# A change to a kernel

A Trainium2 kernel in raw Bass. Each change is traced through the code before it is run; then its result is given, and at the end why.

## The inputs

From the reference program:

~~~python
D_MODEL = 1024
BATCH = 1
SEQ = 1024
DEPTH = 1
SB_HEADS = 8
SB_HEAD_DIM = 64
SB_WIDTH = SB_HEADS * SB_HEAD_DIM
SB_BLOCK = 128
ML_HEADS = 4
ML_HEAD_DIM = 128
ML_WIDTH = ML_HEADS * ML_HEAD_DIM
ML_CHUNK = 64
CONV_WIDTH = 4
PEER_HEADS = 8
PEER_N_KEYS = 128
PEER_N_EXPERTS = PEER_N_KEYS * PEER_N_KEYS
PEER_QUERY_DIM = 256
PEER_HALF = PEER_QUERY_DIM // 2
PEER_TOPK = 16
PEER_TOKEN_BLOCK = 128
RMS_EPS = 1e-6
O_SB = 3 * SB_WIDTH
O_MLQK = O_SB + 2 * ML_WIDTH
O_MLV = O_MLQK + ML_WIDTH
O_MLO = O_MLV + ML_WIDTH
O_MLIF = O_MLO + 2 * ML_HEADS
IN_COLS = O_MLIF + 2 * D_MODEL
kernel_name = 'hybrid_sba_mlstm_peer'
_drawn_inputs = setup_inputs
def setup_inputs(seed: int = 0) -> dict:
    key = jax.random.key(seed)
    ks = jax.random.split(key, 18)
    f32 = jnp.float32
    nrm = lambda k, shape: jax.random.normal(k, shape, f32)
    return {
        'x': nrm(ks[0], (BATCH, SEQ, D_MODEL)),
        'norm_mix_w': 1.0 + 0.02 * nrm(ks[1], (DEPTH, D_MODEL)),
        'w_in': nrm(ks[2], (DEPTH, D_MODEL, IN_COLS)) * D_MODEL ** -0.5,
        'conv_w': nrm(ks[3], (DEPTH, CONV_WIDTH, 2 * ML_WIDTH)) * CONV_WIDTH ** -0.5,
        'conv_b': 0.02 * nrm(ks[4], (DEPTH, 2 * ML_WIDTH)),
        'b_igate': 0.1 * nrm(ks[5], (DEPTH, ML_HEADS)),
        'b_fgate': 3.0 + 3.0 * jax.random.uniform(ks[6], (DEPTH, ML_HEADS), f32),
        'mlstm_norm_w': 1.0 + 0.02 * nrm(ks[7], (DEPTH, ML_WIDTH)),
        'w_branch_sb': nrm(ks[8], (DEPTH, SB_WIDTH, D_MODEL)) * SB_WIDTH ** -0.5,
        'w_branch_ml': nrm(ks[9], (DEPTH, ML_WIDTH, D_MODEL)) * ML_WIDTH ** -0.5,
        'w_out': nrm(ks[10], (DEPTH, D_MODEL, D_MODEL)) * D_MODEL ** -0.5,
        'norm_ffn_w': 1.0 + 0.02 * nrm(ks[11], (DEPTH, D_MODEL)),
        'peer_w_query': nrm(ks[12], (DEPTH, D_MODEL, PEER_HEADS * PEER_QUERY_DIM)) * D_MODEL ** -0.5,
        'peer_keys1': nrm(ks[13], (DEPTH, PEER_HEADS, PEER_N_KEYS, PEER_HALF)) * PEER_HALF ** -0.5,
        'peer_keys2': nrm(ks[14], (DEPTH, PEER_HEADS, PEER_N_KEYS, PEER_HALF)) * PEER_HALF ** -0.5,
        'peer_u': nrm(ks[15], (DEPTH, PEER_N_EXPERTS, D_MODEL)) * D_MODEL ** -0.5,
        'peer_v': 0.5 * nrm(ks[16], (DEPTH, PEER_N_EXPERTS, D_MODEL)),
        'norm_final_w': 1.0 + 0.02 * nrm(ks[17], (D_MODEL,)),
    }
def setup_inputs(seed=0):
    import zlib
    import numpy as np
    out = dict(_drawn_inputs(seed))
    spreads = {}
    factors = {'conv_b': 3.329, 'b_igate': 8.0, 'mlstm_norm_w': 3.095, 'norm_final_w': 2.878}
    for name, (base, spread) in spreads.items():
        noise = np.random.default_rng([zlib.crc32(name.encode()), seed]).standard_normal(out[name].shape)
        drawn = base * np.exp(spread * noise) if base else spread * noise
        out[name] = __import__('jax').numpy.asarray(drawn.astype(out[name].dtype))
    for name, factor in factors.items():
        out[name] = (out[name] * factor).astype(out[name].dtype)
    return out
~~~

## The kernel

This version passes the check below. Parts that the changes do not touch are left out, as marked.

~~~python
import itertools
from contextlib import ExitStack
import numpy as np
import concourse.bass as bass
from concourse import mybir
F32 = mybir.dt.float32
I32 = mybir.dt.int32
U32 = mybir.dt.uint32
ALU = mybir.AluOpType
ACT = mybir.ActivationFunctionType
AX = mybir.AxisListType
P = 128
T = 1024
D = 1024
KD = D // P
TT = T // P
NCH = 512
# ... lines 18 to 22 left out
PH, NKEYS, TOPK = 8, 128, 16
NSEL = PH * TOPK
QT = 2 * PH
# ... lines 26 to 31 left out
NT = 2
N = NT * P
NB = TT // NT
# ... lines 35 to 49 left out
def build(nc, xT, x, vecs, w_feat, w_if, w_tok, w_merge, w_out, w_query, keysT, uv, rows, out):
    ctx = ExitStack()
    with ctx:
        def sem(name):
            return ctx.enter_context(nc.semaphore(name))
        def sb(name, shape, dt=F32):
            return ctx.enter_context(nc.sbuf_tensor(name, shape, dt))
# ... lines 57 to 61 left out
        ident = sb("ident", [P, P])
# ... lines 63 to 69 left out
        vals_sb = sb("vals_sb", [P, TT, SB_HEADS * SB_DIM])
        cmat = sb("cmat", [P, ML_HEADS, ML_DIM + 1])
        nvec = sb("nvec", [P, ML_HEADS, 36])
        tails = sb("tails", [P, N_CONV, CONV - 1])
        mcol = sb("mcol", [ML_HEADS, NB + 1])
# ... lines 75 to 80 stand in the diff
        A_MLK = A_MLQ + 4 * N
        A_MLV = A_MLK + 4 * N
        A_MG = A_MLV + 4 * N
        A_EXT = A_MG + KD * N
        A_REM = A_MLQ
# ... lines 86 to 100 left out
        mgT = cut(A_MG, KD * N).rearrange("p (k t) -> p k t", k=KD)
        hnT = mgT
# ... lines 103 to 125 left out
        HR = 3
        PP = NSEL // 2
        HP = P // 2
        rowsb = sb("rowsb", [P, RS, 2 * D])
        def early_out(n):
            return rowsb[:, 3 + n // 2, n % 2 * D:(n % 2 + 1) * D]
        def early_query(n):
            return rowsb[:, RS - 1, n * D:(n + 1) * D]
# ... lines 134 to 142 left out
        wide = sc[:, :, :].rearrange("p q k -> p (q k)")
        odd = sb("odd", [P, QT * NKEYS])[:, :]
# ... lines 145 to 156 left out
        hnrow = sb("hnrow", [P, HR, D])
        fnorm = sb("fnorm", [P, D])
        acc7 = sb("acc7", [P, D])
        zrow = hnrow[:, (TT + 1) % HR, :]
# ... lines 161 to 169 left out
        def hrow(b, t):
            if b == 0:
                return keys_sb[:, :, (NT + t) * N:(NT + t + 1) * N]
            if (b, t) in H_VALS:
                return vals_sb[:, TT - 2:TT, :].rearrange("p t (a c) -> p (t a) c", c=HQ)
# ... lines 175 to 180 stand in the diff
        def sc_tile(i):
            flat = odd if i % NT == 1 else wide
            return (flat.rearrange("p (q k) -> p q k", k=NKEYS), flat.rearrange("p (h c) -> p h c", h=PH),
                    flat.rearrange("p (n a) -> p n a", a=TOPK))
        X = ps("mixp", [P, 4, NCH])
        yacc = ps("yacc", [P, 2, D])
        def B(n):
            return X[:, n, :] if n < 4 else yacc[:, n // 2 - 2, n % 2 * NCH:(n % 2 + 1) * NCH]
        consts_set, vec_loaded, wif_loaded = sem("consts_set"), sem("vec_loaded"), sem("wif_loaded")
        N_CONST = 17
        x_done = [sem(f"x_done{b}") for b in range(8)]
# ... lines 192 to 197 stand in the diff
        th_ready, rem_ready, wts_ready = sem("th_ready"), sem("rem_ready"), sem("wts_ready")
        neg_ready, ln_ready, m_ready, em_ready, exp_step = (sem(n) for n in (
            "neg_ready", "ln_ready", "m_ready", "em_ready", "exp_step"))
        conv_done, silu_th, qk_ready = sem("conv_done"), sem("silu_th"), sem("qk_ready")
        ex_ready, vw_ready, c_ready = sem("ex_ready"), sem("vw_ready"), sem("c_ready")
        q_ready, qs_ready, rinv_ready, yml_ready = sem("q_ready"), sem("qs_ready"), sem("rinv_ready"), sem("yml_ready")
        kept, mgs_ready, mg_ready = sem("kept"), sem("mgs_ready"), sem("mg_ready")
        xrow_loaded, nrow_loaded = [sem(f"xrow_loaded{t}") for t in range(NT)], sem("nrow_loaded")
        ssq_ready, std_ready, hn_ready = sem("ssq_ready"), sem("std_ready"), sem("hn_ready")
        h_stored = [sem(f"h_stored{i}") for i in range(TT)]
        kT_loaded = [sem(f"kT_loaded{u}") for u in range(2)]
        mix_step, act_step = sem("mix_step"), sem("act_step")
        io_set, first_ready = sem("io_set"), sem("first_ready")
        k_step, experts_ready, gexp_done, gate_step = (sem(n) for n in ("k_step", "experts_ready", "gexp_done", "gate_step"))
        row_loaded = [sem(f"row_loaded{s}") for s in range(RS)]
        h7_loaded, f7_loaded = sem("h7_loaded"), sem("f7_loaded")
        dot_done, gelu_done, wg_done, diag_done, v_done = (sem(n) for n in (
            "dot_done", "gelu_done", "wg_done", "diag_done", "v_done"))
        z7_ready, half_ready = sem("z7_ready"), sem("half_ready")
        y7_part, far_ready, sum7_ready = sem("y7_part"), sem("far_ready"), sem("sum7_ready")
        y7_ready, ss7_ready, std7_ready, rs7_ready, o7_ready, o7_stored = (sem(n) for n in (
# ... lines 219 to 239 left out
        taken, done = [0] * 8, [0] * 8
        def put(key, bank, signals=1):
            place[key] = (bank, taken[bank], done[bank], signals)
            taken[bank] += 1
            done[bank] += signals
        for b in range(NB):
# ... lines 246 to 260 left out
            put(("if", b, 0), 0)
            put(("acol", b), 0)
            for n in range(N_CONV):
                put(("mlqk", b, n), 1 + n % 3)
            put(("mlv", b, 0), 0, 0)
            put(("mlv", b, 1), 3, 4)
            for h in range(ML_HEADS):
                put(("mw", b, h), 1)
                put(("s", b, h), 0)
                put(("nd", b, h), 1, 2)
                if b < NB - 1:
                    put(("kc", b, h), 0, 2)
            for k, (name, n) in enumerate(BULK):
                put((name, b, n), 3 if name == "bsb" else 4 if b == 0 and k % 2 == 1 else 2)
            put(("rb", b, 0), 0)
            put(("rb", b, 1), 1)
# ... lines 277 to 286 stand in the diff
                    put(("sc0", 0), 5)
                    put(("q0", 1), 6, 2)
                    put(("qry", 0, 0, 1), 1, 2)
                else:
                    for f in range(2):
                        put(("qry", b, g, f), 2 * (g % 2) + f, 4 * f)
                for t in range(NT):
                    put(("sc", b, g, t), 2 * (g % 2) + t)
        def bank(key):
            return place[key][0]
        def ready(eng, key, part=None):
            q = place[key]
            eng.wait_ge(x_done[q[0]], q[2] + (q[3] if part is None else part))
        def emptied(eng, key):
            eng.wait_ge(x_taken[place[key][0]], place[key][1] + 1)
        def vacant(eng, key):
            if place[key][1] > 0:
                eng.wait_ge(x_taken[place[key][0]], place[key][1])
# ... lines 305 to 319 left out
        N_MIX, N_OUT, N_HN, N_QRY = len(BULK) + 5, KD + 1, 3, len(QRY) + 3
# ... lines 321 to 359 left out
        N_FIRST = N_NORM + N_PROJ1 + N_PROJ2 + N_MIX + 1
        TOP_EACH, BLOCK_END = 9, 44
# ... lines 362 to 408 left out
        N_HEAD = N_FIRST + 4
        N_REST = N_QRY - 5
        for s in range(N_REST):
            steps[s][0] = 1
        for b in range(1, NB):
            lo = N_REST - 3 if b == 1 else NT * (b - 1) * PP - PP + BLOCK_END
# ... lines 415 to 426 left out
        with nc.Block() as block:
            @block.sync
            def _(sp):
# ... lines 430 to 432 left out
                def load_unit(g):
# ... lines 434 to 461 left out
                    else:
                        k0, g0 = 2 * (k % 4), k // 4
                        ins = sp.dma_start(two, w_query[:, k0:k0 + 2, g0 * NCH:(g0 + 1) * NCH])
                    ins.then_inc(w_loaded[u], 16)
                def refill(b, unit):
                    g = RING_AT[b, unit] + WR
                    if g < len(RING):
                        key, part = unit_key(b, unit)
                        ready(sp, key, part)
                        load_unit(g)
                def mix(b):
                    if b == 0:
                        for t in range(NT):
                            sp.dma_start(xr[:, t, :], x[t * P:(t + 1) * P, :]).then_inc(x_loaded[t], 16)
                        sp.dma_start(vec[:, :], vecs).then_inc(vec_loaded, 16)
                        sp.dma_start(xn, xT.rearrange("(k p) t -> p k t", p=P)[:, :, 0:N]).then_inc(xT_loaded, 16)
                        for n in range(WR):
                            load_unit(n)
# ... lines 480 to 485 stand in the diff
                    for k in range(N_PROJ1):
                        if k < len(PROJ1):
                            refill(b, PROJ1[k])
                        yield
# ... lines 490 to 495 left out
                    for k in range(N_MIX):
# ... lines 497 to 500 left out
                        if b == 0 and 4 <= k < 4 + KD:
                            sp.dma_start(early_out(k - 4), w_out[:, k - 4, :]).then_inc(outw_loaded, 16)
                        if b == 0 and 4 + KD <= k < 6 + KD:
                            n = k - 4 - KD
                            sp.dma_start(early_query(n).rearrange("p (n c) -> p n c", n=4), head_query(n)).then_inc(firstq_loaded, 16)
# ... lines 506 to 519 left out
                later = [mix(b) for b in range(NB)]
# ... lines 521 to 526 left out
                sp.wait_ge(o7_ready, TT)
                sp.dma_start(out[(TT - 1) * P:TT * P, 0:NCH], zrow[:, 0:NCH]).then_inc(o7_stored, 16)
                sp.wait_ge(half_ready, 1)
                sp.dma_start(out[(TT - 1) * P:TT * P, NCH:D], zrow[:, NCH:D]).then_inc(o7_stored, 16)
                sp.wait_ge(o7_stored, (TT + 1) * 16)
            @block.tensor
            def _(pe):
# ... lines 534 to 538 left out
                def full(b, unit, at, src):
                    w = weights(b, unit)
                    key, part = unit_key(b, unit)
# ... lines 542 to 548 left out
                    last.then_inc(x_done[bank(key)], 1)
                def by_token(b, unit):
                    name, n = unit
                    w = weights(b, unit)
                    for t in range(NT):
                        key = (name, b, t)
                        if n == 0:
                            vacant(pe, key)
                        for c in range(2):
                            last = pe.matmul(B(bank(key)), xn[:, 2 * n + c, t * P:(t + 1) * P],
                                             w[:, c * NCH:(c + 1) * NCH], start=n == 0 and c == 0, stop=n == 3 and c == 1)
                    last.then_inc(x_done[bank(key)], 1)
                def query(b, unit):
                    g, m = divmod(unit[1], 4)
                    w = weights(b, unit)
                    for f in range(4):
                        key = ("qry", b, g, f // 2)
                        at = f % 2 * N
                        if m == 0 and f % 2 == 0:
                            vacant(pe, key)
                        for c in range(2):
                            last = pe.matmul(B(bank(key))[:, at:at + N], w[:, c * NCH + f * P:c * NCH + (f + 1) * P],
# ... lines 571 to 587 stand in the diff
                        key = ("hT", b, t, c)
                        vacant(pe, key)
                        for j in range(4):
# ... lines 591 to 610 stand in the diff
                    key = ("qry", 0, 0, 1)
                    if m == 0:
                        vacant(pe, key)
                    for f in range(2):
                        for c in range(4):
                            last = pe.matmul(B(bank(key))[:, f * N:(f + 1) * N], w[:, (2 * c + f) * P:(2 * c + f + 1) * P],
                                             hnT[:, 4 * m + c, :], start=m == 0 and c == 0 and f == 0,
                                             stop=m == 1 and c == 3 and f == 1)
                    last.then_inc(x_done[bank(key)], 1)
                def output(b, unit):
# ... lines 621 to 629 left out
                    last.then_inc(x_done[bank(key)], 1)
                def branch(b, unit, src):
                    w = weights(b, unit)
                    key, part = unit_key(b, unit)
# ... lines 634 to 639 left out
                    last.then_inc(x_done[bank(key)], 1)
                def mix(b):
                    t0 = NT * b
                    for k in range(N_NORM):
# ... lines 644 to 650 left out
                        elif k == 1:
                            for c in range(4):
# ... lines 653 to 658 left out
                                last.then_inc(x_done[c], 1)
# ... lines 660 to 670 left out
                    def logits(v, g):
                        hp, il = queries[v]
                        n = min(NCH, (t0 + il + 1) * P - g * NCH)
                        for h in range(2):
# ... lines 675 to 677 left out
                            pe.matmul(B(at)[:, 0:n], sbq[own, hp, il * P:(il + 1) * P],
                                      keys_sb[own, hp, g * NCH:g * NCH + n], start=True, stop=True).then_inc(x_done[at], 1)
# ... lines 680 to 746 left out
                    for k in range(N_MIX):
# ... lines 748 to 753 left out
                        if h < ML_HEADS and s == 0:
# ... lines 755 to 758 left out
                            last.then_inc(x_done[1], 1)
                            vacant(pe, ("s", b, h))
                            pe.matmul(X[:, 0, 0:N], mlk[:, h, 0:P], mlq[:, h, :], start=True, stop=True)
                            pe.matmul(X[:, 0, N:N + P], mlk[:, h, P:N], mlq[:, h, P:N], start=True,
                                      stop=True).then_inc(x_done[0], 1)
                        if h < ML_HEADS and s == 2:
# ... lines 765 to 772 left out
                            pe.matmul(X[:, 1, P:N], vtok(h, 1), ex[:, N:N + P], start=False, stop=True).then_inc(x_done[1], 1)
                            if b < NB - 1:
# ... lines 775 to 777 left out
                                last.then_inc(x_done[0], 1)
# ... lines 779 to 784 left out
                        if h < ML_HEADS and s == 3:
# ... lines 786 to 789 left out
                            pe.matmul(X[0:36, 1, 0:N], pick[:, 4 - h:40 - h], sqb, start=True, stop=True).then_inc(x_done[1], 1)
                            if b < NB - 1:
# ... lines 792 to 794 left out
                                last.then_inc(x_done[0], 1)
                        if k == AT_ROWS + 2:
                            pe.wait_ge(rinv_ready, b + 1)
                            for r in range(2):
                                vacant(pe, ("rb", b, r))
                                for f in range(2):
                                    last = pe.matmul(X[:, r, f * N:(f + 1) * N], sel[:, 2 * r + f, :], arow, start=True, stop=True)
                                last.then_inc(x_done[r], 1)
                        if AT_BML <= k < AT_BML + 4:
                            if k == AT_BML:
                                pe.wait_ge(yml_ready, (b + 1) * ML_HEADS)
                            branch(b, BRML[k - AT_BML], mlq)
                        yield
# ... lines 808 to 819 stand in the diff
                        at = bank(("sc0", 0))
                        for f in range(2):
                            last = pe.matmul(B(at)[:, f * P:(f + 1) * P], qT[:, f, 0:P], kTc[:, 0, f * P:(f + 1) * P],
# ... lines 823 to 832 stand in the diff
                            pe.wait_ge(mg_ready, KD * b + k + 1)
                            output(b, OUTP[k])
                        yield
                    for k in range(N_HN if b > 0 else 0):
                        if k == 1:
                            for t in range(NT):
                                turn_rows(b, t)
                        yield
                    for k in range(2 if b == 0 else 0, N_QRY):
                        if k == 0:
                            for t in range(NT):
                                for c in range(2):
                                    emptied(pe, ("hT", b, t, c))
# ... lines 846 to 850 left out
                        if k >= 4 and k % 4 == 0:
# ... lines 852 to 859 left out
                            for t in range(NT):
# ... lines 861 to 865 left out
                                last.then_inc(x_done[bank(key)], 1)
                        yield
                def add_rows(i, p):
                    if (i, p) == (0, 0):
                        for n in range(4, 8):
                            pe.wait_ge(x_taken[n], taken[n])
# ... lines 872 to 895 left out
                later = [mix(b) for b in range(NB)]
# ... lines 897 to 965 left out
            def _(act):
                marks = [0]
                def mark(ins):
                    ins.then_inc(act_step, 1)
                    marks[0] += 1
                def settle():
                    act.wait_ge(act_step, marks[0])
                def keep(key, to, src, fn=ACT.Copy, **kw):
                    ready(act, key)
                    act.activation(to, src, fn, **kw).then_inc(x_taken[bank(key)], 1)
# ... lines 976 to 988 left out
                def mix(b):
                    t0 = NT * b
                    for k in range(N_NORM):
# ... lines 992 to 998 left out
                        if k == 2:
# ... lines 1000 to 1004 left out
                            for c in range(KD if b > 0 else 0):
                                key = ("xt", b, c // 2)
                                ready(act, key)
                                ins = act.activation(xn[:, c, :], B(bank(key))[:, c % 2 * N:(c % 2 + 1) * N], ACT.Copy,
                                                     scale=vec[:, V_NORM1 + c:V_NORM1 + c + 1])
# ... lines 1010 to 1052 left out
                    def proj2(k):
# ... lines 1054 to 1064 left out
                        if 2 <= k < 2 + N_CONV:
# ... lines 1066 to 1074 left out
                            ins = act.activation((mlq if n < 4 else mlk)[:, n % 4, :], B(bank(key))[:, 0:N], ACT.Identity,
                                                 scale=vec[:, at:at + 1], bias=vec[:, at + 1:at + 2])
# ... lines 1077 to 1080 left out
                            ins.then_inc(x_taken[bank(key)], 1)
                        if 4 <= k < 4 + N_CONV:
# ... lines 1083 to 1087 left out
                            act.activation(th[:, n % 2, :], src[:, n % 4, :], ACT.Tanh, scale=0.5).then_inc(silu_th, 1)
# ... lines 1089 to 1108 left out
                    for k in range(N_MIX):
# ... lines 1110 to 1125 left out
                        if h < ML_HEADS and s == 1:
                            emptied(act, ("mw", b, h))
                            act.activation(ex[:, 0:NEX], ex[:, 0:NEX], ACT.Exp, scale=-1.0).then_inc(ex_ready, 1)
                        if h < ML_HEADS and s == 3:
                            ready(act, ("nd", b, h), 1)
                            act.activation(sqb, X[:, 1, 0:N], ACT.Square)
                            act.activation(mlq[:, h, :], X[:, 1, 0:N], ACT.Copy).then_inc(kept, 1)
                            if b < NB - 1:
                                ready(act, ("kc", b, h), 1)
                                act.activation(ktok[:, 0:N], X[:, 0, 0:N], ACT.Copy).then_inc(kept, 1)
                        if k == len(BULK):
                            if b < 2:
                                for t in range(NT):
                                    act.dma_start(hrow(b, t), quarters(x[(t0 + t) * P:(t0 + t + 1) * P, :])).then_inc(xrow_loaded[t], 16)
# ... lines 1140 to 1142 left out
                        if k == AT_ROWS:
                            act.wait_ge(q_ready, b + 1)
                            act.activation(arow, arow, ACT.Sqrt, scale=4.0).then_inc(qs_ready, 1)
                        yield
                    def square_row(t):
                        emptied(act, ("o", b, 2 * t + 1))
                        act.activation(quarters(hnrow[:, (t0 + t) % HR, :]), hrow(b, t), ACT.Square,
                                       accum_out=ssq[:, t:t + 1]).then_inc(ssq_ready, 1)
# ... lines 1151 to 1156 stand in the diff
                        act.activation(ss7[:, 1:2], eps[:, 0:1], ACT.Sqrt)
# ... lines 1158 to 1177 stand in the diff
                            act.wait_ge(yml_ready, ML_HEADS * (b + 1))
                            act.dma_start(nrow, rows[0:1, :].broadcast_to([P, D])).then_inc(nrow_loaded, 16)
                        if k == 2:
                            act.wait_ge(mg_ready, KD * (b + 1))
                            for g in range(2):
                                load_keys(g)
                        yield
                    for k in range(N_HN if b > 0 else 0):
                        for t in range(NT):
                            if k == 0:
                                emptied(act, ("o", b, 2 * t + 1))
                                if t0 + t in H_AWAY:
                                    act.dma_start(h_dram[(t0 + t) * P:(t0 + t + 1) * P, :], ht[:, t, :]
                                                  ).then_inc(h_stored[t0 + t], 16)
                                act.wait_ge(dot_done, (t0 - 1) * NSEL)
# ... lines 1193 to 1196 left out
                        if k == 0:
                            act.wait_ge(ssq_ready, t0 + NT)
# ... lines 1199 to 1201 left out
                    for k in range(2 if b == 0 else 0, N_QRY):
# ... lines 1203 to 1209 left out
                        if k >= 4 and k % 4 == 0:
                            g = k // 4 - 1
                            ready(act, ("qry", b, g, 1))
                            for f in range(1 if (b, g) == (0, 0) else 0, 2):
                                key = ("qry", b, g, f)
                                keep(key, qT[:, 2 * f:2 * f + 2, :], B(bank(key)).rearrange("p (c t) -> p c t", c=2))
                        if k >= 5 and k % 4 == 1:
                            g = k // 4 - 1
                            for t in range(NT):
                                key = ("sc", b, g, t)
                                if t == 0:
                                    if b > 0:
# ... lines 1222 to 1230 stand in the diff
                    if (i, first) == (0, 0):
                        act.wait_ge(first_ready, 1)
                    else:
                        act.wait_ge(experts_ready, 4 * i + (first + count) // 2)
                    act.activation(gate[:, i % 2, own], gate_raw[:, own], ACT.Exp).then_inc(gexp_done, 1)
# ... lines 1236 to 1239 left out
                def spread(i, p):
# ... lines 1241 to 1249 left out
                    for k in (2 * p, 2 * p + 1):
                        s = k % RS
                        act.activation(wg[:, s:s + 1], gmt[:, s:s + 1], ACT.Copy,
                                       scale=gate[:, i % 2, k:k + 1]).then_inc(wg_done, 1)
# ... lines 1254 to 1258 left out
                def last_weights():
                    for j in range(2):
# ... lines 1261 to 1265 left out
                        act.activation(wg[:, s:s + 1], gmt[:, s:s + 1], ACT.Copy,
                                       scale=gate[:, (TT - 1) % 2, k:k + 1]).then_inc(wg_done, 1)
                        act.wait_ge(wg_done, (TT - 1) * NSEL + k + 1)
                        act.activation(diag[:, s, :], ident7[:, :], ACT.Copy, scale=wg[:, s:s + 1]).then_inc(diag_done, 1)
# ... lines 1270 to 1277 left out
                def norm(i):
                    act.wait_ge(y7_ready, 2 * (i + 1))
                    act.activation(wide[:, 0:D], acc7[:, :], ACT.Square, accum_out=ss7[:, 0:1]).then_inc(ss7_ready, 1)
                    act.wait_ge(ss7_ready, i + 1)
                    act.activation(ss7[:, 1:2], ss7[:, 0:1], ACT.Sqrt, scale=1.0 / D, bias=eps[:, 0:1]).then_inc(std7_ready, 1)
                act.wait_ge(consts_set, 1)
                act.activation(ss7[:, 1:2], eps[:, 0:1], ACT.Sqrt)
                later = [mix(b) for b in range(NB)]
# ... lines 1286 to 1329 left out
            def _(dve):
                marks = [0]
                def mark(ins):
                    ins.then_inc(mix_step, 1)
                    marks[0] += 1
                def settle():
                    dve.wait_ge(mix_step, marks[0])
                def mix(b):
                    t0 = NT * b
# ... lines 1339 to 1385 left out
                    def conv(n):
# ... lines 1387 to 1389 left out
                        for lag in range(CONV - 1, 0, -1):
                            at = V_CONV + n * (CONV + 1) + CONV - 1 - lag
                            lo = lag if b == 0 else 0
                            ins = dve.scalar_tensor_tensor(dst[:, lo:N], pre[:, n % 2, 4 - lag + lo:4 - lag + N], vec[:, at:at + 1],
# ... lines 1394 to 1450 left out
                    def merge_sb(n):
# ... lines 1452 to 1455 left out
                        ins = dve.scalar_tensor_tensor(mgT[:, n, :], sgt[:, n % 2, :], 1.0, X[:, 3, at:at + N], ALU.add, ALU.mult)
# ... lines 1457 to 1460 left out
                    for k in range(N_MIX):
# ... lines 1462 to 1476 left out
                        if h < ML_HEADS and s == 2:
# ... lines 1478 to 1485 left out
                            dve.scalar_tensor_tensor(ex[:, 0:NEX], X[:, 0, 0:NEX], QK_SCALE, ex[:, 0:NEX], ALU.mult,
                                                     ALU.mult).then_inc(x_taken[0], 1)
                        if 1 <= h <= ML_HEADS and s == 0:
# ... lines 1489 to 1492 left out
                            for r0, at in ((0, N), (32, 0)):
# ... lines 1494 to 1496 left out
                                else:
                                    ins = dve.tensor_tensor(own, own, X[r0:r0 + ML_HEADS, 1, at:at + N], ALU.add)
                            ins.then_inc(x_taken[1], 1)
                            if b < NB - 1:
# ... lines 1501 to 1503 left out
                                else:
                                    ins = dve.scalar_tensor_tensor(cmat[:, e, :], cmat[:, e, :], dcol[:, e:e + 1],
                                                                   X[:, 0, N:N + ML_DIM + 1], ALU.mult, ALU.add)
                                ins.then_inc(x_taken[0], 1)
# ... lines 1508 to 1522 left out
                        if k == AT_ROWS + 1:
                            dve.wait_ge(qs_ready, b + 1)
                            dve.reciprocal(arow, arow).then_inc(rinv_ready, 1)
                        if k == AT_ROWS + 3:
                            for r in range(2):
                                ready(dve, ("rb", b, r))
                                for f in range(2):
                                    e = 2 * r + f
                                    ins = dve.scalar_tensor_tensor(mlq[:, e, :], mlq[:, e, :], vec[:, V_MLNORM + e:V_MLNORM + e + 1],
                                                                   X[:, r, f * N:(f + 1) * N], ALU.mult, ALU.mult)
                                ins.then_inc(x_taken[r], 1)
                            for e in range(ML_HEADS):
                                emptied(dve, ("rb", b, e // 2))
                                emptied(dve, ("mlo", b, e))
                                dve.scalar_tensor_tensor(mlq[:, e, :], mlo[:, e, :], 1.0, mlq[:, e, :], ALU.add,
                                                         ALU.mult).then_inc(yml_ready, 1)
                        if k > AT_BML:
# ... lines 1540 to 1542 left out
                            for n in (2 * j, 2 * j + 1):
                                emptied(dve, ("gml", b, n))
                                at = n % 2 * N
                                ins = dve.scalar_tensor_tensor(gml(n), gml(n), 1.0, B(bank(key))[:, at:at + N],
                                                               ALU.add, ALU.mult)
                            ins.then_inc(x_taken[bank(key)], 1)
                            emptied(dve, key)
                            for n in (2 * j, 2 * j + 1):
                                if n % 2 == 0:
                                    dve.wait_ge(mgs_ready, 4 * b + j + 1)
                                else:
                                    emptied(dve, ("bsb", b, j))
                                dve.tensor_tensor(mgT[:, n, :], mgT[:, n, :], gml(n), ALU.add).then_inc(mg_ready, 1)
                        yield
                    def add_input(n):
# ... lines 1558 to 1583 stand in the diff
                            dve.wait_ge(xrow_loaded[0], 16 * (b + 1))
                            if b < 2:
                                dve.wait_ge(xrow_loaded[1], 16 * (b + 1))
                            ready(dve, ("o", b, 3))
                            for n in range(4):
                                add_input(n)
                        yield
                    for k in range(N_HN if b > 0 else 0):
                        if k == 1:
                            dve.wait_ge(std_ready, b + 2)
                            mark(dve.reciprocal(ssq[:, 0:NT], ssq[:, NT:2 * NT]))
                            dve.wait_ge(nrow_loaded, 16 * (b + 1))
                            settle()
# ... lines 1597 to 1609 left out
                def top_parts(i, first, count):
# ... lines 1611 to 1689 left out
                    dve.tensor_tensor(gate_raw[:, own].rearrange("p (h k) -> p h k", h=count), top[:, two, :],
                                      top[:, two, 0:1].broadcast_to([P, count, TOPK]), ALU.subtract).then_inc(
                                          first_ready if (i, first, count) == (0, 0, 1) else experts_ready, 1)
                    yield
                def gates(i, first, count):
# ... lines 1695 to 1700 left out
                    dve.reciprocal(gs[:, heads], gs[:, heads]).then_inc(gate_step, 1)
                    dve.wait_ge(gate_step, n * 3 + 2)
                    dve.tensor_tensor(g3, g3, gs[:, heads].unsqueeze(2).broadcast_to([P, count, TOPK]),
                                      ALU.mult).then_inc(gate_step, 1)
                def dot(i, k):
# ... lines 1706 to 1712 left out
                    dve.tensor_tensor_reduce(rowsb[:, s, 0:D], rowsb[:, s, 0:D], hnrow[:, i % HR, :], 1.0, 0.0,
                                             ALU.mult, ALU.add, dots[:, s:s + 1]).then_inc(dot_done, 1)
                def residual(i):
# ... lines 1716 to 1720 left out
                    for c in range(D // NCH):
                        at = slice(c * NCH, (c + 1) * NCH)
                        h_ = quarters(acc7[:, at]) if i in H_AWAY else hrow(i // NT, i % NT)[:, 2 * c:2 * c + 2, :]
                        dve.tensor_tensor(quarters(acc7[:, at]), h_, quarters(yacc[:, 0, at]), ALU.add).then_inc(y7_part, 1)
                def residual_far(i):
                    for c in range(D // NCH):
# ... lines 1727 to 1729 left out
                        dve.tensor_tensor(acc7[:, at], acc7[:, at], hnrow[:, i % HR, at], ALU.add).then_inc(y7_ready, 1)
                def final_norm(i):
                    dve.wait_ge(std7_ready, i + 1)
                    dve.reciprocal(ss7[:, 0:1], ss7[:, 1:2]).then_inc(rs7_ready, 1)
                    dve.wait_ge(rs7_ready, i + 1)
                    dve.wait_ge(f7_loaded, 16)
                    dve.scalar_tensor_tensor(acc7[:, :], acc7[:, :], ss7[:, 0:1], fnorm[:, :], ALU.mult, ALU.mult).then_inc(o7_ready, 1)
                dve.wait_ge(vec_loaded, 16)
# ... lines 1738 to 1747 stand in the diff
                parts = itertools.chain.from_iterable(top_parts(*each) for each in todo)
                for i in range(TT):
                    for p in range(PP):
                        dot(i, 2 * p)
# ... lines 1752 to 1756 left out
                        for _n in range(parts_at[i][p]):
                            next(parts, None)
# ... lines 1759 to 1781 left out
                dve.tensor_tensor(acc7[:, 0:NCH], acc7[:, 0:NCH], hnrow[:, i % HR, 0:NCH], ALU.add).then_inc(y7_ready, 1)
                dve.wait_ge(y7_ready, 2 * TT)
                dve.wait_ge(f7_loaded, 16)
                for n, c in enumerate((1, 0)):
                    at = slice(c * NCH, (c + 1) * NCH)
                    dve.tensor_tensor(zrow[:, at], acc7[:, at], fnorm[:, at], ALU.mult).then_inc(z7_ready, 1)
                dve.wait_ge(std7_ready, TT)
                dve.reciprocal(sum7[:, 0:1], ss7[:, 1:2]).then_inc(rs7_ready, 1)
                dve.wait_ge(rs7_ready, TT)
                dve.wait_ge(z7_ready, 2)
                dve.tensor_scalar(zrow[:, 0:NCH], zrow[:, 0:NCH], sum7[:, 0:1], None, ALU.mult).then_inc(o7_ready, 1)
def kernel(**inputs):
# ... lines 1794 to 1817 left out
    rows = np.stack([a["norm_ffn_w"][0], a["norm_final_w"]])
# ... lines 1819 to 1836 left out
~~~

## The check

Each version is built for the chip and then run in the instruction-level simulator with its race detector on. The run must end, and the outputs must be finite and agree with the reference within bounds. A version can fail by a data race, a semaphore race, a deadlock, NaN or inf, wrong values, a read of memory that it has not written, or a refusal by the build. The simulator fills memory that was never written with NaN and refuses most reads of bytes that still belong to an earlier tile.

## Change 1, to the kernel above

~~~diff
--- before.py
+++ after.py
@@ -75,6 +75,8 @@
         dcol = sb("dcol", [P, ML_HEADS])
         acol = sb("acol", [P, ML_HEADS, NT])
         ssq = sb("ssq", [P, 2 * NT])
+        root0 = sb("root0", [P, NT])
+        wcol = sb("wcol", [P, KD])
         wt = sb("wt", [P, WR, KD * P])
         A_SBQ = KD * N
         A_MLQ = A_SBQ + 4 * N
@@ -175,6 +177,7 @@
             return ht[:, t, :].rearrange("p (a c) -> p a c", c=HQ)
         def quarters(ap):
             return ap.rearrange("p (a c) -> p a c", c=HQ)
+        H_PARTS = (range(0, 4), range(4, 6), range(6, 8))
         H_HERE = (0, NB - 1)
         H_VALS = ((1, 0),)
         H_AWAY = [i for i in range(TT) if i // NT not in H_HERE and (i // NT, i % NT) not in H_VALS]
@@ -192,6 +195,7 @@
         x_taken = [sem(f"x_taken{b}") for b in range(8)]
         xT_loaded, ones_set, roots_spread, xn_part = (sem(n) for n in ("xT_loaded", "ones_set", "roots_spread", "xn_part"))
         outw_loaded, firstq_loaded = sem("outw_loaded"), sem("firstq_loaded")
+        wcol_loaded, root_ready = sem("wcol_loaded"), sem("root_ready")
         w_loaded = [sem(f"w_loaded{u}") for u in range(WR)]
         x_loaded = [sem(f"x_loaded{t}") for t in range(NT)]
         xsq_ready, xstd_ready, scale_ready = sem("xsq_ready"), sem("xstd_ready"), sem("scale_ready")
@@ -277,10 +281,12 @@
             for n in range(4):
                 put(("bml", b, n), n % 2)
             for n in range(4):
-                put(("o", b, n), n, n % 2 if b == 0 else KD if n == 3 else 0)
+                put(("o", b, n), n, 1 if b == 0 else KD if n == 3 else 0)
             for t in range(NT):
                 for c in range(2):
                     put(("hT", b, t, c), 2 * t + c)
+                if b == 0:
+                    put(("hT", b, t, 2), 2 * t)
             for g in range(4):
                 if (b, g) == (0, 0):
                     put(("q0", 0), 4, 2)
@@ -480,6 +486,8 @@
                         sp.wait_ge(consts_set, N_CONST)
                         sp.dma_start(wif[:, :, 0:ML_HEADS], w_if[:, :, 0:ML_HEADS]).then_inc(wif_loaded, 16)
                         sp.dma_start(wif[:, :, 32:32 + ML_HEADS], w_if[:, :, ML_HEADS:2 * ML_HEADS]).then_inc(wif_loaded, 16)
+                        sp.dma_start(wcol[:, :], rows[0, :].rearrange("(k p) -> p k", p=P),
+                                     allow_slow_non_contiguous=True).then_inc(wcol_loaded, 16)
                         sp.dma_start(fnorm[:, :], rows[1:2, :].broadcast_to([P, D])).then_inc(f7_loaded, 16)
                     for k in range(N_NORM):
                         yield
@@ -571,17 +579,24 @@
                                              hnT[:, 2 * m + c, :], start=m == 0 and c == 0 and f % 2 == 0,
                                              stop=m == 3 and c == 1 and f % 2 == 1)
                     last.then_inc(x_done[bank(key)], 1)
-                def first_out(t, n):
-                    if (t, n) == (0, 0):
+                def first_out(t, c, n):
+                    if (t, c, n) == (0, 0, 0):
                         pe.wait_ge(outw_loaded, 16 * KD)
-                    for c in range(2):
-                        key = ("o", 0, 2 * t + c)
-                        if n == 0:
-                            vacant(pe, key)
-                        last = pe.matmul(B(bank(key)), mgT[:, n, t * P:(t + 1) * P], early_out(n)[:, c * NCH:(c + 1) * NCH],
-                                         start=n == 0, stop=n == KD - 1)
+                    key = ("o", 0, 2 * t + c)
+                    if n == 0:
+                        vacant(pe, key)
+                    last = pe.matmul(B(bank(key)), mgT[:, n, t * P:(t + 1) * P], early_out(n)[:, c * NCH:(c + 1) * NCH],
+                                     start=n == 0, stop=n == KD - 1)
                     if n == KD - 1:
                         last.then_inc(x_done[bank(key)], 1)
+                def turn_sum(t, part):
+                    key = ("hT", 0, t, part)
+                    emptied(pe, ("o", 0, 2 * t + min(part, 1)))
+                    vacant(pe, key)
+                    for n, k in enumerate(H_PARTS[part]):
+                        at = k % 2 * P
+                        last = pe.transpose(B(bank(key))[:, n * P:(n + 1) * P], hrow(0, t)[:, k // 2, at:at + P], ident[:, :])
+                    last.then_inc(x_done[bank(key)], 1)
                 def turn_rows(b, t):
                     pe.wait_ge(hn_ready, NT * b + t + 1)
                     for c in range(2):
@@ -591,20 +606,20 @@
                             at = (4 * c + j) * P
                             last = pe.transpose(B(bank(key))[:, j * P:(j + 1) * P], hnrow[:, (NT * b + t) % HR, at:at + P], ident[:, :])
                         last.then_inc(x_done[bank(key)], 1)
-                def first_query(t):
+                def first_query(t, m):
                     key = ("q0", t)
-                    for c in range(2):
-                        emptied(pe, ("hT", 0, t, c))
-                    vacant(pe, key)
-                    pe.wait_ge(firstq_loaded, 32)
-                    for m in range(2):
-                        w = early_query(m)
-                        for f in range(2):
-                            for c in range(4):
-                                last = pe.matmul(B(bank(key))[:, f * P:(f + 1) * P], w[:, (2 * c + f) * P:(2 * c + f + 1) * P],
-                                                 hnT[:, 4 * m + c, t * P:(t + 1) * P], start=m == 0 and c == 0 and f == 0,
-                                                 stop=m == 1 and c == 3 and f == 1)
-                        last.then_inc(x_done[bank(key)], 1)
+                    for part in ((0,), (1, 2))[m]:
+                        emptied(pe, ("hT", 0, t, part))
+                    if m == 0:
+                        vacant(pe, key)
+                        pe.wait_ge(firstq_loaded, 32)
+                    w = early_query(m)
+                    for f in range(2):
+                        for c in range(4):
+                            last = pe.matmul(B(bank(key))[:, f * P:(f + 1) * P], w[:, (2 * c + f) * P:(2 * c + f + 1) * P],
+                                             hnT[:, 4 * m + c, t * P:(t + 1) * P], start=m == 0 and c == 0 and f == 0,
+                                             stop=m == 1 and c == 3 and f == 1)
+                    last.then_inc(x_done[bank(key)], 1)
                 def query_head(unit):
                     m = unit[1] - 2
                     w = weights(0, unit)
@@ -808,12 +823,17 @@
                     if b == 0:
                         for n in range(KD):
                             pe.wait_ge(mg_ready, n + 1)
-                            first_out(0, n)
-                        for n in range(3):
-                            first_out(1, n)
-                        turn_rows(0, 0)
-                        first_out(1, 3)
-                        first_query(0)
+                            first_out(0, 0, n)
+                        for n in range(5):
+                            first_out(0, 1, n)
+                        turn_sum(0, 0)
+                        for n in range(5, KD):
+                            first_out(0, 1, n)
+                        first_query(0, 0)
+                        turn_sum(0, 1)
+                        turn_sum(0, 2)
+                        first_query(0, 1)
+                        first_out(1, 0, 0)
                         emptied(pe, ("q0", 0))
                         vacant(pe, ("sc0", 0))
                         pe.wait_ge(kT_loaded[0], 16)
@@ -823,10 +843,14 @@
                                              start=True, stop=True)
                         last.then_inc(x_done[at], 1)
                         yield
-                        for n in range(4, KD):
-                            first_out(1, n)
-                        turn_rows(0, 1)
-                        first_query(1)
+                        for n in range(1, KD):
+                            first_out(1, 0, n)
+                        for n in range(KD):
+                            first_out(1, 1, n)
+                        for part in range(3):
+                            turn_sum(1, part)
+                        for m in range(2):
+                            first_query(1, m)
                         yield
                     for k in range(N_OUT if b > 0 else 0):
                         if k < KD:
@@ -1151,6 +1175,13 @@
                     def keep_turned(t, c):
                         key = ("hT", b, t, c)
                         keep(key, hnT[:, 4 * c:4 * c + 4, t * P:(t + 1) * P], B(bank(key)).rearrange("p (k t) -> p k t", k=4))
+                    def keep_weighted(t, part):
+                        key = ("hT", 0, t, part)
+                        ready(act, key)
+                        for n, k in enumerate(H_PARTS[part]):
+                            last = act.activation(hnT[:, k, t * P:(t + 1) * P], B(bank(key))[:, n * P:(n + 1) * P], ACT.Copy,
+                                                  scale=wcol[:, k:k + 1])
+                        last.then_inc(x_taken[bank(key)], 1)
                     if b == 0:
                         act.wait_ge(yml_ready, ML_HEADS)
                         act.dma_start(nrow, rows[0:1, :].broadcast_to([P, D])).then_inc(nrow_loaded, 16)
@@ -1158,20 +1189,21 @@
                         act.wait_ge(mg_ready, KD)
                         for g in range(2):
                             load_keys(g)
+                        act.wait_ge(wcol_loaded, 16)
                         for t in range(NT):
+                            if t == 1:
+                                yield
+                            keep_weighted(t, 0)
                             square_row(t)
+                            keep_weighted(t, 1)
                             act.wait_ge(ssq_ready, t + 1)
                             act.activation(ssq[:, NT + t:NT + t + 1], ssq[:, t:t + 1], ACT.Sqrt, scale=1.0 / D,
                                            bias=eps[:, 0:1]).then_inc(std_ready, 1)
-                            if t == 1:
-                                yield
-                            keep_turned(t, 0)
-                            if t == 1:
-                                keep_turned(t, 1)
                             keep(("q0", t), qT[:, 0:2, t * P:(t + 1) * P],
                                  B(bank(("q0", t)))[:, 0:2 * P].rearrange("p (c t) -> p c t", c=2))
                             if t == 0:
-                                keep(("sc0", 0), wide[:, 0:2 * P], B(bank(("sc0", 0)))[:, 0:2 * P])
+                                act.wait_ge(root_ready, 1)
+                                keep(("sc0", 0), wide[:, 0:2 * P], B(bank(("sc0", 0)))[:, 0:2 * P], scale=root0[:, 0:1])
                             yield
                     for k in range(N_OUT if b > 0 else 0):
                         if k == 0:
@@ -1222,9 +1254,13 @@
                                         act.wait_ge(experts_ready, 4 * (t0 - 1) + 4)
                                         act.wait_ge(ss7_ready, t0 - 1)
                                     lo = 2 * P if (b, g) == (0, 0) else 0
-                                    keep(key, wide[:, g * NCH + lo:(g + 1) * NCH], B(bank(key))[:, lo:NCH])
+                                    keep(key, wide[:, g * NCH + lo:(g + 1) * NCH], B(bank(key))[:, lo:NCH],
+                                         scale=root0[:, 0:1] if b == 0 else 1.0)
                                 else:
-                                    keep(key, odd[:, g * NCH:(g + 1) * NCH], B(bank(key)))
+                                    if (b, g) == (0, 0):
+                                        act.wait_ge(root_ready, NT)
+                                    keep(key, odd[:, g * NCH:(g + 1) * NCH], B(bank(key)),
+                                         scale=root0[:, 1:2] if b == 0 else 1.0)
                         yield
                 def gates(i, first, count):
                     own = slice(TOPK * first, TOPK * (first + count))
@@ -1558,26 +1594,29 @@
                         own = hrow(b, n // 2)[:, n % 2 * 2:n % 2 * 2 + 2, :]
                         dve.scalar_tensor_tensor(own, quarters(X[:, n, :]), 0.5, own, ALU.mult, ALU.add).then_inc(x_taken[n], 1)
                     def normed(t):
-                        dve.scalar_tensor_tensor(quarters(hnrow[:, (t0 + t) % HR, :]), hrow(b, t), ssq[:, t:t + 1],
+                        root = root0 if b == 0 else ssq
+                        dve.scalar_tensor_tensor(quarters(hnrow[:, (t0 + t) % HR, :]), hrow(b, t), root[:, t:t + 1],
                                                  quarters(nrow), ALU.mult, ALU.mult).then_inc(hn_ready, 1)
                     if b == 0:
                         for t in range(NT):
                             dve.wait_ge(xrow_loaded[t], 16)
-                            ready(dve, ("o", b, 2 * t + 1))
                             for n in (2 * t, 2 * t + 1):
+                                ready(dve, ("o", b, n))
                                 add_input(n)
                             if t == 1:
                                 yield
+                            key = ("hT", b, t, 2)
+                            dve.wait_ge(wcol_loaded, 16)
+                            ready(dve, key)
+                            dve.tensor_tensor(hnT[:, 6:8, t * P:(t + 1) * P],
+                                              B(bank(key))[:, 0:2 * P].rearrange("p (k t) -> p k t", k=2),
+                                              wcol[:, 6:8].unsqueeze(2).broadcast_to([P, 2, P]), ALU.mult
+                                              ).then_inc(x_taken[bank(key)], 1)
                             dve.wait_ge(std_ready, t + 1)
-                            mark(dve.reciprocal(ssq[:, t:t + 1], ssq[:, NT + t:NT + t + 1]))
+                            dve.reciprocal(root0[:, t:t + 1], ssq[:, NT + t:NT + t + 1]).then_inc(root_ready, 1)
                             dve.wait_ge(nrow_loaded, 16)
-                            settle()
+                            dve.wait_ge(root_ready, t + 1)
                             normed(t)
-                            if t == 0:
-                                key = ("hT", b, t, 1)
-                                ready(dve, key)
-                                dve.tensor_copy(hnT[:, 4:8, t * P:(t + 1) * P], B(bank(key)).rearrange("p (k t) -> p k t", k=4)
-                                                ).then_inc(x_taken[bank(key)], 1)
                             yield
                     for k in range(N_OUT if b > 0 else 0):
                         if k == KD:
@@ -1738,10 +1777,9 @@
                 later = [mix(b) for b in range(NB)]
                 for _n in range(N_FIRST):
                     next(later[0])
-                for n, _part in enumerate(top_parts(0, 0, 1)):
-                    if n == 5:
-                        next(later[0])
-                for _n in range(N_HEAD - N_FIRST):
+                for _part in top_parts(0, 0, 1):
+                    pass
+                for _n in range(1 + N_HEAD - N_FIRST):
                     next(later[0])
                 gates(0, 0, 1)
                 todo = [(0, 1, 1)] + [(0, 2 * g, 2) for g in range(1, 4)] + [(i, 2 * g, 2) for i in range(1, TT) for g in range(4)]
~~~

### Trace

1. The diff, hunk by hunk.
 - Buffers: `root0` [P, 2], `wcol` [P, 8] F32. `H_PARTS` = k 0..3, 4..5, 6..7.
 - Semaphores: `wcol_loaded`, `root_ready`.
 - Places: each `("o",0,n)` has 1 signal. A third `("hT",0,t,2)` goes in bank 2t.
 - SP: a strided DMA of `rows[0]` into `wcol`.
 - PE: `first_out(t,c,n)` is one column half. `turn_sum` transposes the un-normalised `hrow(0,t)`. `first_query(t,m)` is split and the sequence is reordered.
 - ACT: `keep_weighted`; scores kept with `scale=root0`; one yield moved.
 - DVE: per-half `ready`, part 2 of hT weighted, reciprocal into `root0`, `tensor_copy` and mark/settle removed. The driver runs `top_parts(0,0,1)` whole, then 5 steps.

2. Space and loading. The buffers add 8 + 32 = 40 bytes per partition; the total cannot be formed. Two semaphores join a set that the printed names leave below the 256 on the core, of which some are reserved. The load `rows[0, :].rearrange("(k p) -> p k", p=P)` gives wcol[p,k] = w[128k+p], the layout of `hnT[p,k,t]`. Single-element runs make 1024 descriptors plus completions over 16 engines, far below 65,535 each. ACT and DVE both execute `wait_ge(wcol_loaded, 16)` before their first read.

3. Is the algebra intact? Old: hnT = h·root·w. New: hnT = h·w, so queries and scores lack a factor that depends only on the token. Scores leave PE with tokens on partitions (`qT[:, f, 0:P]` is the stationary operand), so `root0[:, t:t+1]` as a per-partition scale restores it. The block 0 score keeps are `sc0`, `wide` with `scale=root0[:, 0:1] if b == 0 else 1.0`, and `odd` with `root0[:, 1:2]`. The (0,0,0) tile keeps only columns from 2P on, and `sc0` supplies the first 2P, so neither is scaled twice or skipped. The expert dot uses `hnrow`, which `normed` still multiplies by `root0` and `nrow`. The values agree up to fp32 rounding.

4. Counts on bank 0, relative to o: o, hT0, hT2 are taken indices 0, 1, 2 and done bases 0, 1, 2. PE increments x_done[0] at `first_out(0,0,7)`, `turn_sum(0,0)` and `turn_sum(0,2)`. The takers are add_input(0), ACT `keep_weighted(0,0)` and DVE's `tensor_tensor`. Bank 1 has o and hT1: signals from `first_out(0,1,7)` and `turn_sum(0,1)`, takes by add_input(1) and ACT. Banks 2 and 3 repeat this for t=1. Later entries take their numbers from `put`, so they move with it. q0 keeps 2 signals, one per `first_query` call.

5. `hnT = mgT`: does ACT overwrite merge data still being read? `turn_sum(0,0)` is issued after `first_out(0,1,0..4)`, with 5..7 still to come. `keep_weighted(0,0)` writes only k=0..3, columns 0:P. By the Trainium skill's TensorE page, matmuls complete in program order, so x_done from `turn_sum(0,0)` covers the reads of n=0..4. The remaining matmuls read mgT[:, 5..7]. Parts 1 and 2 write k=4..7 only after transposes issued behind `first_out(0,1,7)`. `first_out(1,...)` reads columns P:2P, which no t=0 write touches. For t=1 all sixteen matmuls precede `turn_sum(1,0)`. DVE's earlier writes of mgT are covered on ACT by `act.wait_ge(mg_ready, KD)`.

6. Do the transposes read finished rows? Part 0 reads `hrow(0,t)[:, 0:2]`, written by add_input(2t), and waits `emptied(("o",0,2t))`. Parts 1 and 2 read [:, 2:4] and wait for o 2t+1. For k=5 the slice is [:, 2, 128:256], feature 2·256+128 = 640 = 5·128, correct.

7. PSUM banks and accumulation. While the group in bank 1 is open, `turn_sum(0,0)` writes bank 0. The q0 group in bank 4 stays open across transposes in banks 1 and 0, so no start clears its bits. Part 2 writes bank 0 only after `vacant` sees ACT's take. ACT then reads bank 1 while DVE reads bank 0. `first_out(1,0,0)` is in bank 2 and `sc0` in bank 5. The DVE operation has one PSUM input, one SBUF broadcast input and an SBUF output, which is legal; `ACT.Copy` with a pointer scale already appears for `xn`. No two engines share a bank.

8. Waiting cycles at t=0. PE first_out(0,0,7) → DVE add_input(0) → PE turn_sum(0,0) → ACT part 0 → PE first_query(0,0). PE first_out(0,1,7) → DVE add_input(1) → PE turn_sum(0,1) and, with part 0 taken, turn_sum(0,2). ACT's `square_row(0)` needs only add_input(1). ACT takes part 1 and DVE part 2, so `first_query(0,1)` runs. DVE next waits `std_ready` 1, which ACT issues before its q0 keep. ACT waits `root_ready` 1 before the sc0 keep, and DVE raises it without needing sc0. At t=1 DVE first finishes `top_parts(0,0,1)`, fed by sc0, then performs add_input(2) and (3). PE and ACT wait for those in the same pattern.

9. Generator steps. ACT still yields three times in this stage; the middle one now precedes the t=1 work. If ACT's gate step comes there, it waits for `first_ready`, which DVE reaches without any t=1 work. DVE yields three times; formerly 1 + 4 nexts followed N_FIRST, now 1 + N_HEAD - N_FIRST = 5. `marks` and `settle` lost one matched pair per t.

10. root0 and ssq hazards. ACT waits `root_ready` 1 before sc0 and NT before the first odd keep, and later uses follow on the same queue. `normed` waits `root_ready` t+1, closing the same-engine read after write. ACT's junk Square output in `hnrow` is ordered before `normed` by `std_ready`. ACT's block 1 writes to ssq come after its wait for `root_ready` NT, so both reciprocals have read their roots. `std_ready` still totals 2 for block 0, matching the later `b + 2`.

11. Does the move of `top_parts` lose an implicit order? `first_ready` can now rise before `first_out(1,...)` has read `early_out`, slots 3..6 of `rowsb`. Formerly the step at n == 5 made DVE wait for o 3 midway. The row-gather issuing lines are left out, so whether slots 3..6 have their own wait cannot be settled. Slot RS-1, read by `first_query(1)`, was never covered by the old step either, since DVE waited there only for o 3. So at least that slot was already ordered some other way. If the hidden wait names `("o",0,3)`, its count is still 1 signal. This remains a residual risk.

12. Weighing. No printed line gives a certain fault. The riskiest new access is ACT's write of hnT over mgT in the middle of the output projection. It closes through `H_PARTS` with `turn_sum(0,0)` behind n=0..4, and through parts 1 and 2 issued after n=7. The unseen gather waits are the main doubt, and would show as a data race. The forecast is a pass.

Verdict before the run: it passes the check (chance of passing: 81 in 100).

### Result

The version passed the check.

## Why change 1 passed

A near version failed with a data race:

~~~text
PsumBankConflict: PSUM bank conflict (core 0): Activation READ(mixp) and the earlier DVE READ(mixp) both use PSUM bank 1, partitions 0-31, and nothing orders them: the earlier instruction is DVE instruction #177 and engine Activation is only synchronized with DVE instructions through #176.
Prior Instruction I-20544 : DVE TensorTensor wait:S[x_done1]>=24 out=[dt.float32@area_set+7680:[[11272, 128], [256, 2], [1, 128]]] in=[dt.float32@mixp_set+768:[[2048, 128], [1, 256]], dt.float32@wcol_set+6:[[8, 128], [1, 2], [0, 128]]] op=AluOpType.mult  update:S[x_taken1]++1
[cut]
~~~

From that version to this one (the hunks that bear on the fault; one other is left out):

~~~diff
--- before.py
+++ after.py
@@ -178,4 +178,5 @@
         def quarters(ap):
             return ap.rearrange("p (a c) -> p a c", c=HQ)
+        H_PARTS = (range(0, 4), range(4, 6), range(6, 8))
         H_HERE = (0, NB - 1)
         H_VALS = ((1, 0),)
@@ -285,4 +286,6 @@
                 for c in range(2):
                     put(("hT", b, t, c), 2 * t + c)
+                if b == 0:
+                    put(("hT", b, t, 2), 2 * t)
             for g in range(4):
                 if (b, g) == (0, 0):
@@ -587,11 +590,11 @@
                     if n == KD - 1:
                         last.then_inc(x_done[bank(key)], 1)
-                def turn_sum(t, c):
-                    key = ("hT", 0, t, c)
-                    emptied(pe, ("o", 0, 2 * t + c))
+                def turn_sum(t, part):
+                    key = ("hT", 0, t, part)
+                    emptied(pe, ("o", 0, 2 * t + min(part, 1)))
                     vacant(pe, key)
-                    for j in range(4):
-                        at = j % 2 * P
-                        last = pe.transpose(B(bank(key))[:, j * P:(j + 1) * P], hrow(0, t)[:, 2 * c + j // 2, at:at + P], ident[:, :])
+                    for n, k in enumerate(H_PARTS[part]):
+                        at = k % 2 * P
+                        last = pe.transpose(B(bank(key))[:, n * P:(n + 1) * P], hrow(0, t)[:, k // 2, at:at + P], ident[:, :])
                     last.then_inc(x_done[bank(key)], 1)
                 def turn_rows(b, t):
@@ -606,10 +609,9 @@
                 def first_query(t, m):
                     key = ("q0", t)
-                    emptied(pe, ("hT", 0, t, m))
+                    for part in ((0,), (1, 2))[m]:
+                        emptied(pe, ("hT", 0, t, part))
                     if m == 0:
                         vacant(pe, key)
                         pe.wait_ge(firstq_loaded, 32)
-                    else:
-                        pe.wait_ge(half_turned, t + 1)
                     w = early_query(m)
                     for f in range(2):
@@ -830,4 +832,5 @@
                         first_query(0, 0)
                         turn_sum(0, 1)
+                        turn_sum(0, 2)
                         first_query(0, 1)
                         first_out(1, 0, 0)
@@ -845,6 +848,6 @@
                         for n in range(KD):
                             first_out(1, 1, n)
-                        turn_sum(1, 0)
-                        turn_sum(1, 1)
+                        for part in range(3):
+                            turn_sum(1, part)
                         for m in range(2):
                             first_query(1, m)
@@ -1173,12 +1176,11 @@
                         key = ("hT", b, t, c)
                         keep(key, hnT[:, 4 * c:4 * c + 4, t * P:(t + 1) * P], B(bank(key)).rearrange("p (k t) -> p k t", k=4))
-                    def keep_weighted(t, c, chunks, done):
-                        key = ("hT", 0, t, c)
+                    def keep_weighted(t, part):
+                        key = ("hT", 0, t, part)
                         ready(act, key)
-                        for j in chunks:
-                            k = 4 * c + j
-                            last = act.activation(hnT[:, k, t * P:(t + 1) * P], B(bank(key))[:, j * P:(j + 1) * P], ACT.Copy,
+                        for n, k in enumerate(H_PARTS[part]):
+                            last = act.activation(hnT[:, k, t * P:(t + 1) * P], B(bank(key))[:, n * P:(n + 1) * P], ACT.Copy,
                                                   scale=wcol[:, k:k + 1])
-                        last.then_inc(done, 1)
+                        last.then_inc(x_taken[bank(key)], 1)
                     if b == 0:
                         act.wait_ge(yml_ready, ML_HEADS)
@@ -1192,7 +1194,7 @@
                             if t == 1:
                                 yield
-                            keep_weighted(t, 0, range(4), x_taken[bank(("hT", 0, t, 0))])
+                            keep_weighted(t, 0)
                             square_row(t)
-                            keep_weighted(t, 1, range(2), half_turned)
+                            keep_weighted(t, 1)
                             act.wait_ge(ssq_ready, t + 1)
                             act.activation(ssq[:, NT + t:NT + t + 1], ssq[:, t:t + 1], ACT.Sqrt, scale=1.0 / D,
@@ -1604,9 +1606,9 @@
                             if t == 1:
                                 yield
-                            key = ("hT", b, t, 1)
+                            key = ("hT", b, t, 2)
                             dve.wait_ge(wcol_loaded, 16)
                             ready(dve, key)
                             dve.tensor_tensor(hnT[:, 6:8, t * P:(t + 1) * P],
-                                              B(bank(key))[:, 2 * P:4 * P].rearrange("p (k t) -> p k t", k=2),
+                                              B(bank(key))[:, 0:2 * P].rearrange("p (k t) -> p k t", k=2),
                                               wcol[:, 6:8].unsqueeze(2).broadcast_to([P, 2, P]), ALU.mult
                                               ).then_inc(x_taken[bank(key)], 1)
~~~

The weakest place is the split of the turned rows between two engines. ACT weights chunks 4 and 5, DVE weights 6 and 7, and nothing orders the two against each other.

In the near version both halves sat in the bank of `("hT", 0, t, 1)`. ACT read `[:, j * P:(j + 1) * P]` for j = 0, 1 after `ready(act, key)`. DVE read `[:, 2 * P:4 * P]` after `S[x_done1]>=24`. The message names this DVE read, at `mixp_set+768` (512 + 256, bank 1, so t = 0), against an unordered Activation read, likely that of `keep_weighted(0, 1, range(2), half_turned)`. Disjoint columns and two reads do not help: the Trainium skill's PSUM page says any two different engines on one bank and quadrant at once collide, reads included.

Here `put(("hT", b, t, 2), 2 * t)` moves DVE's chunks to bank 0 (bank 2 for t = 1), while part 1 stays in bank 1 (bank 3). Bank 0 was itself read by ACT for part 0, but `vacant(pe, key)` in `turn_sum` holds part 2's transposes until that take. DVE's `ready` on part 2 then orders its read behind ACT's. `first_query(t, 1)` waits for both parts through `emptied(pe, ("hT", 0, t, part))`.

On a chip. No chip run of this version is shown, and a pass in the simulator leaves that open.

The trace in hindsight. The forecast was right. Step 7 decided it: ACT on bank 1, DVE on bank 0, and `vacant` ahead of part 2. Two statements are too wide. Step 7, "No two engines share a bank": bank 0 is used by PE, DVE and ACT in turn; what holds is that no two use it unordered. Step 11, DVE "waited there only for o 3": the old step also executed `dve.wait_ge(xrow_loaded[t], 16)` for t = 1. Step 11's doubt about `rowsb` slots 3 to 6 rested on left-out gather lines; the race detector's clean run settles it for the simulator. Step 2's semaphore total also rested partly on lines not printed.

To carry over. When the evacuation of one PSUM tile is split between ACT and DVE, check that their parts lie in different banks or 32-partition quadrants, or that a semaphore orders the two reads; disjoint columns of one bank and quadrant are not enough.
